# A change to a kernel

A Trainium2 kernel in raw Bass. Each change is traced through the code before it is run; then its result is given, and at the end why.

## The inputs

From the reference program:

~~~python
D_MODEL = 1024
BATCH = 1
SEQ = 512
DEPTH = 1
DEC_BATCH = 8
DEC_SEQ = 16
PAST_LEN = 1024
CHUNK = 64
GLA_BLOCK = 16
EPS = 1e-6
SSD_HEADS = 16
SSD_HEAD_DIM = 64
SSD_INNER = SSD_HEADS * SSD_HEAD_DIM
SSD_GROUPS = 2
SSD_STATE = 128
SSD_CONV = 4
SSD_CONV_DIM = SSD_INNER + 2 * SSD_GROUPS * SSD_STATE
GLA_HEADS = 4
GLA_DK = 128
GLA_DV = 256
GLA_RANK = 16
GLA_TAU = 16.0
ML_HEADS = 4
ML_DK = 256
ML_DV = 256
ML_INNER = ML_HEADS * ML_DV
FFN_HIDDEN = -(-8 * D_MODEL // (3 * 256)) * 256
IN_SPLITS = (SSD_INNER, SSD_CONV_DIM, SSD_HEADS,
             GLA_HEADS * GLA_DK, GLA_HEADS * GLA_DK, GLA_HEADS * GLA_DV,
             GLA_HEADS * GLA_DV, GLA_RANK,
             ML_HEADS * ML_DK, ML_HEADS * ML_DK, ML_INNER,
             ML_HEADS, ML_HEADS, ML_INNER,
             3 * D_MODEL)
IN_DIM = sum(IN_SPLITS)
kernel_name = 'gated_parallel_ssd_gla_mlstm_stream_step'
~~~

The reference program's inputs, by name, type and shape:

~~~text
x_prompt: float32 [1, 512, 1024]
x_sample: float32 [8, 16, 1024]
c_prompt: float32 [1, 1024]
c_sample: float32 [8, 1024]
state_ssd_conv: float32 [1, 8, 3, 1536]
state_ssd: float32 [1, 8, 16, 64, 128]
state_gla: float32 [1, 8, 4, 128, 256]
state_mlstm_c: float32 [1, 8, 4, 256, 256]
state_mlstm_n: float32 [1, 8, 4, 256]
state_mlstm_m: float32 [1, 8, 4]
w_ada: float32 [1, 1024, 6144]
b_ada: float32 [1, 6144]
g_pre_mix: float32 [1, 1024]
g_post_mix: float32 [1, 1024]
g_pre_ffn: float32 [1, 1024]
g_post_ffn: float32 [1, 1024]
w_in: float32 [1, 1024, 12840]
ssd_conv_w: float32 [1, 4, 1536]
ssd_conv_b: float32 [1, 1536]
ssd_dt_bias: float32 [1, 16]
ssd_a_log: float32 [1, 16]
ssd_d: float32 [1, 16]
ssd_norm: float32 [1, 1024]
gla_w_gate: float32 [1, 16, 512]
gla_b_gate: float32 [1, 512]
gla_norm: float32 [1, 1024]
ml_b_i: float32 [1, 4]
ml_b_f: float32 [1, 4]
ml_b_o: float32 [1, 1024]
ml_norm: float32 [1, 1024]
b_branch: float32 [1, 3072]
w_br_ssd: float32 [1, 1024, 1024]
w_br_gla: float32 [1, 1024, 1024]
w_br_ml: float32 [1, 1024, 1024]
w_out: float32 [1, 1024, 1024]
w_ffn_gate: float32 [1, 1024, 2816]
w_ffn_up: float32 [1, 1024, 2816]
w_ffn_down: float32 [1, 2816, 1024]
~~~

## The kernel

This version passes the check below. Parts that the changes do not touch are left out, as marked.

~~~python
from contextlib import ExitStack
import numpy as np
import concourse.bass as bass
from concourse import mybir
F32 = mybir.dt.float32
F32R = mybir.dt.float32r
BF16 = mybir.dt.bfloat16
ALU = mybir.AluOpType
ACT = mybir.ActivationFunctionType
AX = mybir.AxisListType.X
P = 128
D = 1024
KT = D // P
SEQ, DEC_B, DEC_S = 512, 8, 16
T = SEQ + DEC_B * DEC_S
NT = T // P
# ... lines 17 to 20 left out
XBC = 1536
# ... lines 22 to 104 left out
ADA_FIRST = 2 * D // CB
ADA_ALL = 6 * D // CB
QUADS = 4
# ... lines 108 to 110 left out
        last = nc.tensor.matmul(acc[j * 32:(j + 1) * 32, :], c_t[:, k, :], w[:, j * CB:(j + 1) * CB],
                                start=(k == 0), stop=(k == KT - 1))
# ... lines 113 to 151 left out
class Projection:
# ... lines 153 to 158 left out
        E = m.sem
# ... lines 160 to 195 left out
        self.blocks, self.free_at, held, at = {}, {}, [None] * 8, None
# ... lines 197 to 254 left out
        before = [k for k in range(n) if self.slot[k] == s]
# ... lines 256 to 277 left out
    def split_lo(self, dve, n, q):
# ... lines 279 to 283 left out
        self.nc.vector.tensor_tensor(lo[:, k, 0:w], raw[:, k, 0:w], hi[:, k, 0:w].bitcast(F32), ALU.subtract
# ... lines 285 to 287 left out
    def block_source(self, n, q):
        if self.chunks[n].how == "down":
            return self.raw[:, self.slot[n]].rearrange("p (k c) w -> p k (c w)", k=2)[:, q, :]
        if q == 2:
            return self.ffn.s1[:].rearrange("p (k c) -> p k c", k=4)
# ... lines 293 to 297 left out
    def block_hi(self, act, n, q):
# ... lines 299 to 301 left out
        if self.chunks[n].how == "wino":
            self.ffn.summed(act, n, q)
        self.nc.scalar.activation(self.block(self.hi, n, q), self.block_source(n, q), ACT.Copy).then_inc(self.hi_done, 1)
    def block_lo(self, dve, n, q):
        if self.chunks[n].how == "wino":
            self.ffn.sum(dve, n, q)
        dve.wait_ge(self.hi_done, self.index[n, q] + 1)
        self.nc.vector.tensor_tensor(self.block(self.lo, n, q), self.block_source(n, q),
                                     self.block(self.hi, n, q).bitcast(F32), ALU.subtract).then_inc(self.lo_done, 1)
# ... lines 311 to 315 left out
    def multiply(self, pe, u):
# ... lines 317 to 326 left out
        if c.how == "down":
            return self.ffn.multiply(pe, self.nth[u], n, x, self.out(u), self.acc_full)
        if c.how == "wino":
            return self.ffn.multiply_quarter(pe, n, x, self.out(u)[:, 0:HALF], self.acc_full)
# ... lines 331 to 362 left out
    def act_unit(self, act, u):
# ... lines 364 to 370 left out
        if u >= 2:
            self.act_store(act, u - 2)
            if self.units[u - 2][1] == 6 and self.how(u - 2) == "wino":
                self.ffn.split_hi(act, 2 * self.chunks[self.units[u - 2][0]].dst + 1, self.units[u - 2][0], 2)
# ... lines 375 to 403 left out
        elif c.how == "wino":
            self.ffn.act_quarter(act, u, n, x, acc[:, 0:HALF], read)
        elif c.how == "up" and x % 2 == 0:
            act.wait_ge(self.acc_full, u + 1)
            self.ffn.gate(act, self.nth[u] // 2, acc[:, 0:HALF], read)
    def act_late(self, act, u):
# ... lines 410 to 416 left out
        elif how == "up" and self.units[u][1] % 2 == 1:
            self.ffn.split_hi(act, self.nth[u] // 2, *self.units[u])
        elif how == "wino" and self.units[u][1] == 6:
            n = self.units[u][0]
            self.ffn.split_hi(act, 2 * self.chunks[n].dst, n, 0)
# ... lines 422 to 436 left out
    def dve_unit(self, dve, u):
# ... lines 438 to 458 left out
        elif c.how == "up" and x % 2 == 1:
            dve.wait_ge(self.acc_full, u + 1)
            self.ffn.up(dve, self.nth[u] // 2, acc[:, 0:HALF], read)
        elif c.how == "wino":
            self.dve_late(dve, u - 1)
            self.dve_last(dve, u - 2)
            self.ffn.dve_quarter(dve, u, n, x, acc[:, 0:HALF], read)
        elif c.how == "down":
            self.dve_late(dve, u - 1)
            self.dve_last(dve, u - 2)
            self.ffn.add(dve, u, self.nth[u], x, acc, read)
        if u and c.how not in ("wino", "down"):
            self.dve_late(dve, u - 1)
    def dve_late(self, dve, u):
# ... lines 473 to 475 left out
        elif how == "up" and self.units[u][1] % 2 == 1:
            self.ffn.split_lo(dve, self.nth[u] // 2, *self.units[u])
    def dve_last(self, dve, u):
        n, x = self.units[u]
        if self.how(u) == "wino" and x == 6:
            for half in range(2):
                self.ffn.split_lo(dve, 2 * self.chunks[n].dst + half, n, 2 * half)
# ... lines 483 to 516 left out
class Head(Stage):
# ... lines 518 to 528 left out
        self.bias, self.rows = m.sb("bias", [P, CB]), m.sb("rows", [P, CB])
# ... lines 530 to 536 left out
        E = self.m.sem
# ... lines 538 to 555 left out
    def act_start(self, act):
        E, nc = self.m.sem, self.nc
        act.wait_ge(E("c_in"), 32)
        nc.scalar.activation(self.c_silu[:], self.c_rows[:], ACT.Silu).then_inc(E("silu"), 1)
        for t in range(NT + 1):
# ... lines 561 to 564 left out
            if t:
                for q in range(2):
                    act.wait_ge(E("tr"), 2 * (t - 1) + q + 1)
                    nc.scalar.activation(self.xt[:, 4 * q:4 * q + 4, (t - 1) * P:t * P],
                                         self.mx[:, 2 * ((t - 1) % 2) + q, :].rearrange("p (k c) -> p k c", k=4), ACT.Copy
                                         ).then_inc(E("turned"), 1)
# ... lines 571 to 573 left out
        for part, k in self.ORDER:
# ... lines 575 to 586 left out
        E, nc, stat = self.m.sem, self.nc, self.stat
# ... lines 588 to 595 left out
    def dve_start(self, dve):
        E, nc = self.m.sem, self.nc
# ... lines 598 to 608 left out
        nc.vector.tensor_tensor(self.rows[:], self.proj.acc[:, 1], self.bias[:], ALU.add).then_inc(E("rows"), 1)
# ... lines 610 to 621 left out
        for n, (part, k) in enumerate(self.ORDER):
# ... lines 623 to 634 left out
            nc.vector.tensor_tensor(self.lo[at], self.xt[at], self.hi[at].bitcast(F32), ALU.subtract).then_inc(E("lo"), 1)
# ... lines 636 to 643 left out
    def pe_start(self, pe):
        E, nc = self.m.sem, self.nc
# ... lines 646 to 651 left out
        for t in range(NT):
            pe.wait_ge(E("xs"), t + 1)
            for q in range(2):
                if t >= 2:
                    pe.wait_ge(E("turned"), 2 * (t - 2) + q + 1)
# ... lines 657 to 667 left out
        pe.wait_ge(E("turned"), 2 * NT)
# ... lines 669 to 680 left out
class Convolution(Stage):
# ... lines 682 to 684 left out
    STEPS = [("conv", c) for c in range(XBC // P + 2)]
# ... lines 686 to 690 left out
        self.rows, self.bias_rows = early_rows[0:NR, 0:XBC], early_rows[0:8 * KT, XBC:XBC + P]
# ... lines 692 to 699 left out
        E = m.sem
# ... lines 701 to 784 left out
        at = self.bank(c) * 512
# ... lines 786 to 795 left out
        at = self.bank(c) * 512
# ... lines 797 to 818 left out
class Ssd(Stage):
# ... lines 820 to 822 left out
    STEPS = ([("prep", k) for k in (0, 4, 1, 2, 3)]
# ... lines 824 to 852 left out
        rows = lambda ap: ap.rearrange("(c a) (g j h) q n -> a g c (h q) j n", a=2, g=G, h=2)
# ... lines 854 to 863 left out
        E = self.m.sem
# ... lines 865 to 874 left out
        E = self.m.sem
# ... lines 876 to 878 left out
        E, kind = self.m.sem, step[0]
# ... lines 880 to 913 left out
        E, nc = self.m.sem, self.nc
# ... lines 915 to 925 left out
        E, i, g = self.m.sem, gi // 2, gi % 2
# ... lines 927 to 931 left out
        E, nc, sm, kind = self.m.sem, self.nc, self.sm, step[0]
# ... lines 933 to 980 left out
        E, i = self.m.sem, qi // 4
# ... lines 982 to 984 left out
        for part, da in enumerate((self.da_hi[:].bitcast(F32), self.da_lo[:])):
# ... lines 986 to 988 left out
        E = self.m.sem
# ... lines 990 to 995 left out
        part = self.w[:, g, 4 * half:4 * half + 4, :]
# ... lines 997 to 999 left out
        E, i, g = self.m.sem, gi // 2, gi % 2
# ... lines 1001 to 1005 left out
        E, i, g = self.m.sem, gi // 2, gi % 2
# ... lines 1007 to 1014 left out
        E, i, g = self.m.sem, gi // 2, gi % 2
# ... lines 1016 to 1020 left out
        E, i, g = self.m.sem, gi // 2, gi % 2
# ... lines 1022 to 1027 left out
        E = self.m.sem
# ... lines 1029 to 1033 left out
    def dve(self, dve, step):
        E, nc, sm, kind = self.m.sem, self.nc, self.sm, step[0]
# ... lines 1036 to 1043 left out
        elif step == ("prep", 4):
# ... lines 1045 to 1054 left out
            nc.vector.tensor_tensor(self.da_lo[:], sm[:, self.DA], self.da_hi[:].bitcast(F32), ALU.subtract)
# ... lines 1056 to 1066 left out
        elif step == ("prep", 2):
            dve.wait_ge(E("last"), 1)
            nc.vector.tensor_tensor(sm[:, self.TA], self.sums(1), sm[:, self.AC], ALU.subtract).then_inc(E("tail"), 1)
# ... lines 1070 to 1126 left out
        E, nc = self.m.sem, self.nc
# ... lines 1128 to 1137 left out
        E, nc, sq = self.m.sem, self.nc, self.sq[:, i % 2]
# ... lines 1139 to 1143 left out
        E, kind = self.m.sem, step[0]
# ... lines 1145 to 1155 left out
        E, nc = self.m.sem, self.nc
# ... lines 1157 to 1164 left out
        for part in range(2):
# ... lines 1166 to 1168 left out
        E, i, g = self.m.sem, gi // 2, gi % 2
# ... lines 1170 to 1181 left out
        E, nc, sm, kind = self.m.sem, self.nc, self.sm, step[0]
# ... lines 1183 to 1276 left out
class Gla(Stage):
# ... lines 1278 to 1281 left out
    STEPS = ([("gate", k) for k in range(3)] + [("ln", 0)]
# ... lines 1283 to 1305 left out
        rows = lambda ap: ap.rearrange("(c a) h k v -> a h k c v", a=2)
# ... lines 1307 to 1323 left out
        E = self.m.sem
# ... lines 1325 to 1329 left out
        E, s, tok = self.m.sem, i % 2, slice(i * P, (i + 1) * P)
# ... lines 1331 to 1335 left out
        E, s, tok = self.m.sem, i % 2, slice(i * P, (i + 1) * P)
# ... lines 1337 to 1345 left out
        E = self.m.sem
# ... lines 1347 to 1349 left out
        E, kind = self.m.sem, step[0]
# ... lines 1351 to 1386 left out
        E = self.m.sem
# ... lines 1388 to 1394 left out
        E, nc, kind = self.m.sem, self.nc, step[0]
# ... lines 1396 to 1433 left out
        E, nc, sq = self.m.sem, self.nc, self.sq
# ... lines 1435 to 1438 left out
    def pool(self, pool, step):
        E, nc, kind, W = self.m.sem, self.nc, step[0], self.W
        if kind == "tile":
            for i, t in self.active(step):
                n = self.NL[i]
                if t <= n + 1:
# ... lines 1445 to 1450 left out
                    if t < n:
# ... lines 1452 to 1454 left out
                        nc.gpsimd.tensor_tensor(e[:, :, 0, :], r, b[:, :, 0, :], ALU.subtract)
                        nc.gpsimd.tensor_tensor(e[:, :, 1, :], b[:, :, 1, :], r, ALU.subtract)
                    elif t == n:
                        nc.gpsimd.tensor_copy(e, bc)
                    else:
# ... lines 1460 to 1462 left out
                        nc.gpsimd.tensor_tensor(self.flat(e).rearrange("p (n w) -> p n w", w=w), end, b, ALU.subtract)
# ... lines 1464 to 1469 left out
        E, nc, n = self.m.sem, self.nc, self.NL[i]
# ... lines 1471 to 1490 left out
        E, nc, n = self.m.sem, self.nc, self.NL[i]
# ... lines 1492 to 1502 left out
        E = self.m.sem
# ... lines 1504 to 1513 left out
    def dve(self, dve, step):
        E, nc, kind, H = self.m.sem, self.nc, step[0], self.H
# ... lines 1516 to 1524 left out
        elif kind == "ln":
            for t in range(NT):
                dve.wait_ge(E("ln"), t + 1)
                nc.vector.scalar_tensor_tensor(self.la[:, t], self.la[:, t], 0.0, self.tmp_la[:, t], ALU.min,
                                               ALU.subtract).then_inc(E("la"), 1)
# ... lines 1530 to 1575 left out
        E, nc, kind, H, V = self.m.sem, self.nc, step[0], self.H, self.V
# ... lines 1577 to 1604 left out
        E, nc, n, H = self.m.sem, self.nc, self.NL[i], self.H
# ... lines 1606 to 1661 left out
class Mlstm(Stage):
# ... lines 1663 to 1668 left out
    STEPS = ([("gate", 0), ("gate", 1)]
# ... lines 1670 to 1700 left out
        rows = lambda ap: ap.rearrange("(c e) h (a p) k -> e h c p a k", e=2, p=P)
        self.c_rows, self.c_new_rows = rows(c_in), rows(out_sample[0])
    def over(self, eng):
        E = self.m.sem
# ... lines 1705 to 1710 left out
        E, s, tok = self.m.sem, i % 2, slice(i * P, (i + 1) * P)
# ... lines 1712 to 1715 left out
        E = self.m.sem
# ... lines 1717 to 1729 left out
        E = self.m.sem
# ... lines 1731 to 1733 left out
        E, kind, H = self.m.sem, step[0], self.H
# ... lines 1735 to 1784 left out
        E = self.m.sem
# ... lines 1786 to 1793 left out
        E, nc, kind, H = self.m.sem, self.nc, step[0], self.H
# ... lines 1795 to 1857 left out
        E, nc, sq = self.m.sem, self.nc, self.sq
# ... lines 1859 to 1871 left out
        E, nc, sm = self.m.sem, self.nc, self.sm[:, i % 2]
# ... lines 1873 to 1887 left out
        E = self.m.sem
# ... lines 1889 to 1897 left out
    def dve(self, dve, step):
        E, nc, kind, H = self.m.sem, self.nc, step[0], self.H
        if step == ("gate", 0):
# ... lines 1901 to 1910 left out
            nc.vector.scalar_tensor_tensor(self.gt[:, :, H:2 * H], self.gt[:, :, H:2 * H], 0.0, self.gt2[:, 2], ALU.min,
                                           ALU.subtract).then_inc(E("lf"), 1)
        elif step == ("gate", 1):
# ... lines 1914 to 1916 left out
            nc.vector.tensor_tensor(self.u[:], self.gt[:, :, 0:H], sums, ALU.subtract)
            dve.drain().then_inc(E("u"), 1)
        elif kind == "src":
# ... lines 1920 to 1928 left out
            nc.vector.tensor_tensor(sm[:, self.WI, :], sm[:, self.MI, :], sm[:, self.G, :], ALU.subtract)
            nc.vector.tensor_scalar(sm[:, self.F, :], sm[:, self.G, :], -1.0, None, ALU.mult)
            dve.drain().then_inc(E("neg_g"), 1)
        elif kind == "wts":
# ... lines 1933 to 1937 left out
            nc.vector.tensor_tensor(ends[:, 2, :], ends[:, 0, :], ends[:, 1, :], ALU.subtract)
# ... lines 1939 to 2020 left out
        E, nc, kind, H, mx = self.m.sem, self.nc, step[0], self.H, self.mx
# ... lines 2022 to 2158 left out
class AdaRest(Stage):
    NG = (ADA_ALL - ADA_FIRST) // QUADS
    NB = 4
    STEPS = [("ada", n) for n in range((ADA_ALL - ADA_FIRST) // QUADS * KT)] + [("cols", 0)]
# ... lines 2163 to 2168 left out
        self.rows = m.sb("rows", [P, self.NG, CB])
# ... lines 2170 to 2201 left out
    def turned(self, h):
        return self.mx[:, 5 * (1 - h), 256:512].rearrange("p (a k s) -> p a k s", a=2, s=32)
    def quad(self, part, k):
        at = D + part * D + k * P
        return at // QW, (at % QW) // CB, at % CB
    def pe(self, pe, step):
        if step[0] == "cols":
            pe.wait_ge(self.row_done, self.NG)
            for part in range(2):
                if part:
                    pe.wait_ge(self.m.sem("cols_tr"), 1)
                for k in range(KT):
                    g, j, c = self.quad(part, k)
                    rows = slice(32 * j, 32 * j + 32)
                    self.nc.tensor.transpose(self.turned(k // 4)[:, part, k % 4], self.rows[rows, g, c:c + P],
# ... lines 2217 to 2224 left out
    def dve(self, dve, step):
        if step[0] == "cols":
            dve.wait_ge(self.m.sem("cols_tr"), 2)
            for h in range(2):
                k, cols = slice(4 * h, 4 * h + 4), self.turned(h)[:, :, :, 0:NSTREAM]
# ... lines 2230 to 2244 left out
class Small(Stage):
    STEPS = [("small", 0)]
# ... lines 2247 to 2267 left out
class Merge(Stage):
    NB, RING = 3, 4
    STEPS = [("rows", i, t) for i in range(3) for t in range(NT)]
# ... lines 2271 to 2286 left out
        E = self.m.sem
# ... lines 2288 to 2292 left out
        E = self.m.sem
# ... lines 2294 to 2308 left out
        E = self.m.sem
# ... lines 2310 to 2324 left out
        E = self.m.sem
# ... lines 2326 to 2334 left out
    def dve(self, dve, step):
        E = self.m.sem
# ... lines 2337 to 2339 left out
        for k in range(KT):
            at = (slice(None), k, slice(t * P, (t + 1) * P))
            last = self.nc.vector.scalar_tensor_tensor(self.yt[i][1][at],
                                                       self.mx[:, 2 * (n % 2) + k // 4, (k % 4) * P:(k % 4 + 1) * P],
                                                       self.norm_cols[:, i * KT + k:i * KT + k + 1],
                                                       self.yt[i][0][at].bitcast(F32), ALU.mult, ALU.subtract)
# ... lines 2346 to 2353 left out
        E, nc = self.m.sem, self.nc
        i, c = nth // 16, nth % 16
        at = (slice(None), c // 2, slice((c % 2) * HALF, (c % 2 + 1) * HALF))
# ... lines 2357 to 2368 left out
        at = (slice(None), c // 2, slice((c % 2) * HALF, (c % 2 + 1) * HALF))
        return self.acts[0][at], self.acts[1][at], self.merged[at]
    def split_hi(self, act, nth):
        E = self.m.sem
# ... lines 2373 to 2376 left out
    def split_lo(self, dve, nth):
        E = self.m.sem
        hi, lo, src = self.split(nth)
        dve.wait_ge(E("m_hi"), nth - 32 + 1)
        self.nc.vector.tensor_tensor(lo, src, hi.bitcast(F32), ALU.subtract).then_inc(E("m_lo"), 1)
class Norm(Stage):
    STEPS = [(k, t) for t in range(NT) for k in ("root", "sum", "scale", "turn")]
# ... lines 2384 to 2406 left out
    def load_res(self, sp, t):
        E = self.m.sem
        if t:
            sp.wait_ge(E("x1"), t)
        sp.dma_start(self.res[:], self.x_rows(t)).then_inc(E("res_in"), 16)
    def sp(self, sp, step):
        E, (kind, t) = self.m.sem, step
# ... lines 2414 to 2416 left out
        elif kind == "sum":
            if t + 1 < NT:
                self.load_res(sp, t + 1)
            else:
                sp.wait_ge(E("x1"), NT)
# ... lines 2422 to 2431 left out
    def act(self, act, step):
        E, nc, (kind, t) = self.m.sem, self.nc, step
        if kind == "root":
            act.drain()
            nc.scalar.activation(self.junk[:], self.mix[:, t % 2], ACT.Square, accum_out=self.stat[:, t, 0:1])
            act.drain().then_inc(E("squared"), 1)
        elif kind == "sum":
            act.wait_ge(E("x1"), t + 1)
            nc.scalar.activation(self.junk[:], self.mix[:, t % 2], ACT.Square, accum_out=self.stat[:, t, 3:4])
            act.drain().then_inc(E("squared"), 1)
        elif kind == "turn":
            for q in range(2):
                act.wait_ge(E("moved"), 2 * t + q + 1)
                nc.scalar.activation(self.acts[0][:, 4 * q:4 * q + 4, t * P:(t + 1) * P],
                                     self.part(t, q), ACT.Copy).then_inc(E("hi"), 1)
    def part(self, t, q):
        return self.yf[:, 4 * q:4 * q + 4, t * P:(t + 1) * P]
    def pool(self, pool, step):
        E, nc, (kind, t) = self.m.sem, self.nc, step
        if step == ("root", 0):
            pool.wait_ge(self.proj.merge.m.sem("m_lo"), 16)
            nc.gpsimd.memset(self.power[:], -0.5)
            pool.drain()
        if kind in ("root", "sum"):
            a, eps = (0, 4 * EPS) if kind == "root" else (3, EPS)
            pool.wait_ge(E("squared"), 2 * t + (kind == "sum") + 1)
            nc.gpsimd.tensor_scalar(self.stat[:, t, a + 1:a + 2], self.stat[:, t, a:a + 1], 1.0 / D, eps, ALU.mult, ALU.add)
            pool.drain()
            nc.gpsimd.tensor_tensor(self.stat[:, t, a + 2:a + 3], self.stat[:, t, a + 1:a + 2], self.power[:], ALU.pow
                                    ).then_inc(E("root"), 1)
    def dve(self, dve, step):
        E, nc, (kind, t) = self.m.sem, self.nc, step
        if kind == "sum":
            if t == 0:
                dve.wait_ge(self.proj.mo_bias_in, 64)
                for v in range(2):
                    nc.vector.tensor_tensor(self.gate[:, v], self.gate[:, v], self.g_rows[:], ALU.mult)
                dve.drain()
            mix = self.mix[:, t % 2]
            dve.wait_ge(E("root"), 2 * t + 1)
            nc.vector.scalar_tensor_tensor(mix, mix, self.stat[:, t, 2:3], self.gate[:, 0 if t < NPT else 1], ALU.mult,
                                           ALU.mult)
            dve.drain()
            dve.wait_ge(E("res_in"), 16 * (t + 1))
            nc.vector.tensor_tensor(mix, mix, self.res[:], ALU.add).then_inc(E("x1"), 1)
        elif kind == "scale":
            dve.wait_ge(E("root"), 2 * t + 2)
            if t:
                dve.wait_ge(E("tr"), 2 * t)
            nc.vector.tensor_scalar(self.h[:], self.mix[:, t % 2], self.stat[:, t, 5:6], None, ALU.mult).then_inc(E("h"), 1)
        elif kind == "turn":
            n = 1 if t < NPT else DEC_B
            s = slice(0, 1) if t < NPT else slice(1, NSTREAM)
            split = lambda ap: ap.rearrange("p (k s c) -> p k s c", k=4, s=n)
            own = lambda q: self.part(t, q).rearrange("p k (s c) -> p k s c", s=n)
            wide = lambda part, q: self.mod_cols[:, part, 4 * q:4 * q + 4, s].unsqueeze(3).to_broadcast([P, 4, n, P // n])
            for q in range(2):
                dve.wait_ge(E("tr"), 2 * t + q + 1)
                nc.vector.tensor_tensor(own(q), split(self.mx[:, 2 * (t % 2) + q, :]), wide(1, q), ALU.mult
                                        ).then_inc(E("tr_read"), 1)
                dve.drain()
                nc.vector.tensor_tensor(own(q), own(q), wide(0, q), ALU.add
                                        ).then_inc(E("moved"), 1)
            for q in range(2):
                at = (slice(None), slice(4 * q, 4 * q + 4), slice(t * P, (t + 1) * P))
                dve.wait_ge(E("hi"), 2 * t + q + 1)
                nc.vector.tensor_tensor(self.acts[1][at], self.part(t, q),
                                        self.acts[0][at].bitcast(F32), ALU.subtract).then_inc(E("lo"), 1)
    def pe(self, pe, step):
        E, nc, (kind, t) = self.m.sem, self.nc, step
        if kind != "turn":
            return
        pe.wait_ge(E("h"), t + 1)
        for q in range(2):
            if t >= 2:
                pe.wait_ge(E("tr_read"), 2 * (t - 2) + q + 1)
            for k in range(4):
                last = nc.tensor.transpose(self.mx[:, 2 * (t % 2) + q, k * P:(k + 1) * P],
                                           self.h[:, (4 * q + k) * P:(4 * q + k + 1) * P], self.ident)
            last.then_inc(E("tr"), 1)
    def ready(self, pe, x):
# ... lines 2513 to 2519 stand in the diff
    def __init__(self, nc, m, norm, mod, g_post, y_rows, proj):
        self.nc, self.m, self.norm, self.mod, self.g_post, self.y_rows, self.proj = nc, m, norm, mod, g_post, y_rows, proj
        proj.read += [m.sem("read%d" % b) for b in range(2, 8)]
        self.t_hi, self.t_lo = m.sb("t_hi", [P, 4, 4, HALF], F32R), m.sb("t_lo", [P, 4, 4, HALF], F32R)
        self.total = m.sb("total", [P, NT, D])
        self.fs, self.s1, self.temps = (proj.f0, norm.f1), proj.s1, norm.temps
        self.sg, self.f = norm.sg, proj.mo_bias[:, 0:2 * HALF].rearrange("p (s t) -> p s t", s=2)
        spare = [c for c in proj.chunks if c.how == "down"][-2]
        self.spare = proj.chunks.index(spare)
        self.gate_rows = proj.raw[:, proj.slot[self.spare]].rearrange("p (v k) c -> p v (k c)", v=2)
        self.gp = norm.h
        raw = proj.raw[:, 1 - proj.slot[self.spare]].rearrange("p (v k) c -> p v (k c)", v=2)
        yf, temps = norm.yf[:].rearrange("p k t -> p (k t)"), self.temps[:].rearrange("p a c -> p (a c)")
        self.x1 = [yf[:, 0:D], yf[:, D:2 * D], raw[:, 0], raw[:, 1], temps[:, 8 * HALF - D:]]
    def over(self, eng):
        pass
    def sp(self, sp, step):
        if step[0] == "start":
            self.sp_start(sp)
        elif step[0] == "x1":
            self.norm.x1_stored(sp, NT)
            sp.wait_ge(self.proj.acc_full, self.proj.first[self.spare + 1] + 1)
            for t in range(NT):
                sp.dma_start(self.x1[t], self.norm.x1_rows[t * P:(t + 1) * P, :]).then_inc(self.m.sem("x1_in%d" % t), 16)
        elif step[0] == "last":
            self.sp_tile(sp, step[1])
    def gate(self, act, k, acc, read):
        E = self.m.sem
        if k >= 2:
            act.wait_ge(E("product"), k - 1)
        self.nc.scalar.activation(self.sg[:, k % 2], acc, ACT.Silu).then_inc(read, 1)
        act.drain().then_inc(E("silu"), 1)
    def up(self, dve, k, acc, read):
        E = self.m.sem
        dve.wait_ge(E("silu"), k + 1)
        if k >= 2:
            dve.wait_ge(E("f_hi"), k - 1)
        self.nc.vector.tensor_tensor(self.f[:, k % 2], acc, self.sg[:, k % 2], ALU.mult).then_inc(read, 1)
        dve.drain().then_inc(E("product"), 1)
    def place(self, part, n, x):
        j = self.proj.chunks[n].dst
        half = x // 2
        return self.fs[(j // 2) % 2][:, part, j % 2, half * HALF:(half + 1) * HALF]
    def product(self, k, n, x):
        return self.f[:, k % 2] if self.proj.chunks[n].how == "up" else self.temps[:, self.F1 if x // 2 else self.F0]
    def split_hi(self, act, k, n, x):
        E = self.m.sem
        j = self.proj.chunks[n].dst
        act.wait_ge(E("product"), k + 1)
        if j == 2:
            act.wait_ge(E("t_lo"), 4)
        if j >= 4:
            act.wait_ge(E("down"), 10 * (j // 2 - 1))
        self.nc.scalar.activation(self.place(0, n, x), self.product(k, n, x), ACT.Copy).then_inc(E("f_hi"), 1)
    def split_lo(self, dve, k, n, x):
        E = self.m.sem
        dve.wait_ge(E("f_hi"), k + 1)
        self.nc.vector.tensor_tensor(self.place(1, n, x), self.product(k, n, x), self.place(0, n, x).bitcast(F32),
                                     ALU.subtract).then_inc(E("f_lo"), 1)
    def sum(self, dve, n, q):
        E, nc, proj = self.m.sem, self.nc, self.proj
        X = lambda i, l: proj.quarter(n, i, l)
        if q == 0:
            dve.wait_ge(proj.loaded[proj.slot[n]], proj.load_count[n])
            nc.vector.tensor_tensor(proj.block_source(n, 2), X(1, 0), X(1, 1), ALU.add).then_inc(E("sums"), 1)
            dve.drain()
            nc.vector.tensor_tensor(X(1, 0), X(0, 0), X(1, 0), ALU.subtract).then_inc(E("sums"), 1)
        elif q == 3:
            dve.drain()
            nc.vector.tensor_tensor(X(0, 0), X(1, 1), X(1, 0), ALU.subtract).then_inc(E("sums"), 1)
        elif q == 4:
            dve.drain()
            nc.vector.tensor_tensor(X(0, 1), X(0, 1), X(0, 0), ALU.subtract).then_inc(E("sums"), 1)
    def summed(self, act, n, q):
        made = {2: 1, 4: 3, 5: 4, 6: 4}.get(q)
        if made:
            act.wait_ge(self.m.sem("sums"), 4 * (self.proj.chunks[n].dst - self.FIRST) + made)
    def multiply_quarter(self, pe, n, x, out, acc_full):
        nc, (hi, lo) = self.nc, self.norm.acts
        whi, wlo = self.proj.block(self.proj.hi, n, x), self.proj.block(self.proj.lo, n, x)
# ... lines 2600 to 2604 left out
        else:
            part = {2: 0, 4: 2, 6: 1, 3: 3}[x]
            pe.wait_ge(self.m.sem("t_lo"), part + 1)
            ahi, alo = self.t_hi[:, part], self.t_lo[:, part]
# ... lines 2609 to 2613 left out
    def act_quarter(self, act, u, n, x, acc, read):
        E, nc, w = self.m.sem, self.nc, self.proj.chunks[n].dst - self.FIRST
        if x == 1:
            if w:
                act.wait_ge(E("quarter"), 3 * (w - 1) + 2)
            else:
                act.wait_ge(E("t_lo"), 4)
# ... lines 2621 to 2630 left out
        E, nc, proj, w = self.m.sem, self.nc, self.proj, self.proj.chunks[n].dst - self.FIRST
        bank, free = lambda q: proj.unit_out(n, q), lambda q: proj.read[WINO_BANK[q]]
        add = lambda out, a, b: nc.vector.tensor_tensor(self.temps[:, out], a, self.temps[:, b], ALU.add)
        if x == 1:
            dve.wait_ge(free(1), proj.rank[u] + 1)
            add(self.G0, bank(0), self.P1).then_inc(free(0), 1)
            dve.drain().then_inc(E("quarter"), 1)
        elif x == 4:
            dve.wait_ge(proj.acc_full, u + 1)
            add(self.U, bank(4), self.P1).then_inc(free(4), 1)
            dve.drain().then_inc(E("quarter"), 1)
            add(self.W, bank(2), self.U)
            dve.drain()
        elif x == 5:
            dve.wait_ge(proj.acc_full, u + 1)
            add(self.G1, bank(5), self.W).then_inc(free(5), 1)
            dve.drain().then_inc(E("quarter"), 1)
        elif x == 6:
            dve.wait_ge(proj.acc_full, u + 1)
            add(self.V, bank(6), self.U).then_inc(free(6), 1)
            dve.drain()
            add(self.F0, bank(3), self.V).then_inc(free(3), 1)
            add(self.F1, bank(2), self.V).then_inc(free(2), 1)
            dve.drain()
            for half in range(2):
                dve.wait_ge(E("silu"), 2 * (w + self.FIRST) + half + 1)
                f = self.temps[:, self.F0 + half]
                nc.vector.tensor_tensor(f, f, self.temps[:, self.G0 + half], ALU.mult)
                dve.drain().then_inc(E("product"), 1)
    def multiply(self, pe, nth, n, x, out, acc_full):
        E, nc = self.m.sem, self.nc
        i, t, c = nth // 10, x // 2, x % 2
        pe.wait_ge(E("f_lo"), 4 * (i + 1))
        tok, col = slice(t * P, (t + 1) * P), slice(c * CB, (c + 1) * CB)
        f = self.fs[i % 2]
        for k in range(2):
            whi, wlo = (self.proj.block(part, n, k)[:, col] for part in (self.proj.hi, self.proj.lo))
            held = x < self.HELD
            nc.tensor.matmul(out, f[:, 0, k, tok], wlo, start=(k == 0 and not (held and i)), stop=False)
            nc.tensor.matmul(out, f[:, 1, k, tok], whi, start=False, stop=False)
            last = nc.tensor.matmul(out, f[:, 0, k, tok], whi, start=False,
                                    stop=(k == 1 and (not held or i == self.NG // 2 - 1)))
        last.then_inc(acc_full, 1)
    def add(self, dve, u, nth, x, acc, read):
        E, nc = self.m.sem, self.nc
        if nth == 0:
            self.norm.x1_stored(dve, NT)
        final = nth >= self.NG // 2 * 10 - 10
        part = self.total[:, x // 2, (x % 2) * CB:(x % 2 + 1) * CB]
        if x < self.HELD and not final:
            return
        dve.wait_ge(self.proj.acc_full, u + 1)
        if x < self.HELD:
            nc.vector.tensor_copy(part, acc).then_inc(read, 1)
        elif nth < 10:
            nc.vector.tensor_copy(part, acc).then_inc(read, 1)
        else:
            nc.vector.tensor_tensor(part, part, acc, ALU.add).then_inc(read, 1)
        if x == 9:
            dve.drain().then_inc(E("down"), 10)
        if final:
            dve.drain().then_inc(E("tile"), 1)
            if x % 2 == 1:
                self.gated(dve, x // 2)
    def pe(self, pe, step):
        pass
    def sp_start(self, sp):
        E = self.m.sem
        sp.wait_ge(self.proj.lo_done, self.proj.index[self.spare, 1] + 1)
        sp.dma_start(self.gp[:], rows_of(self.g_post, P)).then_inc(E("gate_in"), 16)
        for v in range(2):
            load_modulation(sp, self.gate_rows[:, v, :], self.mod, 5, E("gate_in"), v == 1)
    def dve_start(self, dve):
        dve.wait_ge(self.m.sem("gate_in"), 48)
        for v in range(2):
            self.nc.vector.tensor_tensor(self.gate_rows[:, v], self.gate_rows[:, v], self.gp[:], ALU.mult)
        dve.drain()
    T_PARTS = ((0, 0), (0, 1), (1, 1), (1, 0))
    def t_part(self, k):
        l, half = self.T_PARTS[k]
# ... lines 2711 to 2729 stand in the diff
        if step[0] != "last":
            return
        t = step[1]
        E, nc, stat = self.m.sem, self.nc, self.norm.stat
        for c in range(2):
            col = slice(c * CB, (c + 1) * CB)
            act.wait_ge(E("tile"), 2 * t + c + 1)
            nc.scalar.activation(self.temps[:].rearrange("p a c -> p (a c)")[:, col], self.total[:, t, col], ACT.Square, scale=D ** -0.5,
                                 accum_out=stat[:, t, c:c + 1])
            act.drain().then_inc(E("squared"), 1)
    def pool(self, pool, step):
        if step[0] != "last":
            return
        t = step[1]
        E, nc, stat = self.m.sem, self.nc, self.norm.stat
        pool.wait_ge(E("squared"), 2 * t + 1)
        nc.gpsimd.tensor_scalar(stat[:, t, 3:4], stat[:, t, 0:1], 1.0, EPS, ALU.mult, ALU.add)
        pool.drain()
        pool.wait_ge(E("squared"), 2 * t + 2)
        nc.gpsimd.tensor_tensor(stat[:, t, 4:5], stat[:, t, 3:4], stat[:, t, 1:2], ALU.add)
        pool.drain()
        nc.gpsimd.tensor_tensor(stat[:, t, 2:3], stat[:, t, 4:5], self.norm.power[:], ALU.pow).then_inc(E("root"), 1)
    def dve(self, dve, step):
        t = step[1]
        E, nc, y = self.m.sem, self.nc, self.total[:, t]
        if step[0] == "turned":
            return self.dve_turned(dve, t)
        if step[0] == "rows":
            return self.dve_start(dve)
        if step[0] != "last":
            return
        dve.wait_ge(E("root"), t + 1)
        dve.wait_ge(E("x1_in%d" % t), 16)
        for c in range(2):
            col = slice(c * CB, (c + 1) * CB)
            nc.vector.scalar_tensor_tensor(y[:, col], self.slot(t)[:, col], self.norm.stat[:, t, 2:3],
                                           self.x1[t][:, col], ALU.mult, ALU.add).then_inc(E("y"), 1)
    def slot(self, t):
        return self.norm.junk[:] if t % 2 else self.gp[:]
    def gated(self, dve, t):
        if t >= 2:
            dve.wait_ge(self.m.sem("y"), 2 * (t - 1))
        self.nc.vector.tensor_tensor(self.slot(t), self.total[:, t], self.gate_rows[:, 0 if t < NPT else 1], ALU.mult)
        dve.drain()
    def sp_tile(self, sp, t):
        E = self.m.sem
        for c in range(2):
            col = slice(c * CB, (c + 1) * CB)
            sp.wait_ge(E("y"), 2 * t + c + 1)
            sp.dma_start(self.y_rows(t)[:, col], self.total[:, t, col]).then_inc(E("stored"), 16)
def spread(plan, stage, steps, units):
    done = 0
    for n, u in enumerate(units):
        plan.append((None, u))
        upto = (n + 1) * len(steps) // len(units)
        plan += [(stage, step) for step in steps[done:upto]]
        done = upto
def lead(plan, stage, units):
    for n, u in enumerate(units):
        plan.append((None, u))
        if n == len(units) - 3:
            plan.append((stage, "early"))
def layer(nc, products, consts, masks, act_hi, act_lo, proj, a, outs, c_t, mod, scratch, shared, x_rows, y_rows):
    pt, pm, gt, ys = scratch
    small_cm, small_tm, br_bias, norm_cols, g_cols, mod_cols, pre_cols, mods, table, x, xt, early_rows = shared
    sems = Ctx(nc, products, "mx_")
    mx = products.enter_context(nc.psum_tensor("mx", [P, 6, 512], F32))
    first = lambda how, k=0: proj.first[[n for n, c in enumerate(proj.chunks) if c.how == how][k]]
    u_small, u_z = first("small"), first("silu_tm")
    u_qk, u_gv = first("copy_cm"), first("copy_tm")
    u_gr, u_mq = u_gv + 20, first("copy_cm", 4)
    u_mv, u_mo, u_br, u_merge, u_out = first("copy_tm", 4), first("bias_tm"), first("gate_cm"), first("merge"), first("out")
    u_up = first("up")
    where = {}
    def landed(kinds, last, name):
        def wait(sp):
            proj.landed(sp, kinds, last)
            assert where["u"] >= last + 1, (name, where["u"], last)
        return wait
    with ExitStack() as keep:
        early, opening = SharedSems(sems, "shared", 68), SharedSems(sems, "opening", 40)
        late, last, second = early.again(), early.again(), opening.again()
        area = lambda stack, tag, shared=None, single=(): Area(nc, stack, sems, tag, shared, single)
        k = area(keep, "kp_")
        x_tm, b_tm, bc_cm = k.sb("x_tm", [P, NT, D]), k.sb("b_tm", [P, NT, 2 * SSD_N]), k.sb("bc_cm", [P, 4, T])
        with ExitStack() as own:
            conv = Convolution(nc, area(own, "cv_", early), consts, mx, (x_tm, b_tm, bc_cm, br_bias, norm_cols, g_cols, pre_cols),
                               (a["b_branch"][0], a["ssd_norm"][0], a["gla_norm"][0], a["ml_norm"][0],
                                a["g_pre_ffn"][0], a["g_pre_mix"][0]),
                               (a["state_ssd_conv"][0].rearrange("b r n -> (b r) n"), a["ssd_conv_w"][0],
                                a["ssd_conv_b"][0]), (outs[2][0, 0], outs[8][0]),
                               early_rows, proj.mo_bias[:, 4 * P:4 * P + Convolution.NC * Convolution.NR].rearrange(
                                   "p (c r) -> p c r", c=Convolution.NC))
            ada = AdaRest(nc, area(own, "ar_", early), consts, mx, c_t, a["w_ada"], a["b_ada"], mod, mod_cols, g_cols,
                          opening.handles[-2:])
            small = Small(nc, area(own, "sl_", early), consts, mx, small_cm, small_tm, u_small + 1, proj)
        with ExitStack() as own:
            ssd = Ssd(nc, area(own, "ss_", early, ("st_out",)), consts, masks, mx, (x_tm, b_tm, bc_cm), small_tm, pm,
                      (a["ssd_dt_bias"][0], a["ssd_a_log"][0], a["ssd_d"][0]), a["state_ssd"][0], outs[3][0, 0],
                      outs[9][0], ys[0], landed(("tm",), u_z + 20, "z"))
    with ExitStack() as own:
        gla = Gla(nc, area(own, "gl_", second, ("s_out0", "s_out1", "s_out2", "s_out3")), consts, mx, small_cm, pt, pm, a["gla_w_gate"][0], a["gla_b_gate"][0],
                  a["state_gla"][0], outs[4][0, 0], outs[10][0], ys[1], landed(("tm", "cm"), u_gv + 20, "gv"),
                  landed(("tm",), u_gr + 20, "gr"))
    with ExitStack() as own:
        mlstm = Mlstm(nc, area(own, "ml_", late, ("pc_out", "c_out0", "c_out1", "c_out2")), consts, masks, mx, small_tm, pt, pm, a["ml_b_i"][0], a["ml_b_f"][0],
                      a["state_mlstm_c"][0], a["state_mlstm_n"][0], a["state_mlstm_m"][0], [o[0, 0] for o in outs[5:8]],
                      [o[0] for o in outs[11:14]], ys[2], landed(("tm", "cm"), u_mv + 20, "mv"),
                      landed(("tm",), u_mo + 20, "mo"))
    with ExitStack() as own:
        merge = Merge(nc, area(own, "mg_"), consts, mx, ys, gt, norm_cols, (act_hi, act_lo), proj, u_merge)
    with ExitStack() as own:
        area(own, "no_").sb("yt", [P, 2, KT, T])
        norm = Norm(nc, area(own, "no_", last), consts, mx, mod, a["g_post_mix"][0], x_rows, mod_cols, (act_hi, act_lo),
                    proj, ys[0])
    with ExitStack() as own:
        ffn = Ffn(nc, area(own, "ff_", last, ("stored",)), norm, mod, a["g_post_ffn"][0], y_rows, proj)
    with ExitStack() as own:
        head = Head(nc, area(own, "hd_", opening), consts, mx, proj, conv, (act_hi, act_lo), c_t, table, masks(None),
                    a["table"], (a["c_prompt"], a["c_sample"]), x_rows, a["w_ada"], a["b_ada"], mods,
                    proj.mo_bias[:, 0:4 * P].rearrange("p (j c) -> p j c", c=P), x, xt)
    conv.PREV = ada.PREV = (head,)
    ssd.PREV, gla.PREV, mlstm.PREV, merge.PREV, norm.PREV = (conv, ada, small), (ssd,), (gla,), (mlstm,), (merge,)
    proj.mo_bias_in = sems.sem("mo_bias")
    proj.head, proj.conv, proj.merge, proj.norm, proj.ffn, proj.mx = head, conv, merge, norm, ffn, mx
    plan = [(ada, "early")]
    for u in range(u_z):
        plan.append((None, u))
        n, x = proj.units[u]
        if proj.how(u) == "conv" and x % 2:
            plan.append((conv, conv.STEPS[proj.chunks[n].dst + x // 2]))
        if 5 <= u < 22:
            plan.append((ada, ada.STEPS[u - 5]))
    n_conv = sum(s is conv for s, _ in plan)
    rest = conv.STEPS[n_conv:]
    for k, s in enumerate(rest):
        plan += [(None, u_z + k), (conv, s)]
    plan.append((small, small.STEPS[0]))
    u_ssd = u_z + len(rest)
    split = ssd.STEPS.index(("b", 0, 0)) + 1
    spread(plan, ssd, ssd.STEPS[:split], range(u_ssd, u_qk + 2))
    spread(plan, ssd, ssd.STEPS[split:], range(u_qk + 2, u_gr - 1))
    lead(plan, gla, range(u_gr - 1, u_gr + 4))
    spread(plan, gla, gla.STEPS, range(u_gr + 4, u_mo - 1))
    split = mlstm.STEPS.index(("head", 0, 3)) + 1
    lead(plan, mlstm, range(u_mo - 1, u_mo + 4))
    spread(plan, mlstm, mlstm.STEPS[:split], range(u_mo + 4, u_br + 2))
    spread(plan, mlstm, mlstm.STEPS[split:], range(u_br + 2, u_merge - 12))
    lead(plan, merge, range(u_merge - 12, u_merge - 8))
    spread(plan, merge, merge.STEPS[:NT], range(u_merge - 8, u_merge))
    spread(plan, merge, merge.STEPS[NT:2 * NT], range(u_merge, u_merge + 14))
    spread(plan, merge, [], range(u_merge + 14, u_merge + 16))
    spread(plan, merge, merge.STEPS[2 * NT:], range(u_merge + 16, u_merge + 30))
    spread(plan, merge, [], range(u_merge + 30, u_out))
    for u in range(u_out, len(proj.units)):
        plan.append((None, u))
        v = u - u_out - 3
        plan += [(norm, s) for k, s in enumerate(norm.STEPS) if v == 4 * (k // 4) + k % 4]
# ... lines 2888 to 2894 stand in the diff
    early_starts = [s for s, x in plan if x == "early"]
    def enter(eng, stage):
        stage.begin(eng)
        if stage in (mlstm, norm):
            eng.wait_ge(sems.sem("cleared"), 1 if stage is mlstm else 2)
    def turn(eng, stage, step, go):
        if step == stage.STEPS[0]:
            enter(eng, stage)
        go(eng, step)
    def recycle(pool, stage):
        stage.begin(pool)
        for sem in early.handles:
            pool.sem_clear(sem)
        pool.drain().then_inc(sems.sem("cleared"), 1)
    def close(eng, stage, step):
        if step == stage.STEPS[-1]:
            stage.end(eng)
    with nc.Block() as block:
        @block.scalar
        def _(act):
            head.act_start(act)
            for stage, x in plan:
                if stage is None:
                    proj.act_unit(act, x)
                elif x != "early":
                    turn(act, stage, x, stage.act)
                    close(act, stage, x)
        @block.vector
        def _(dve):
            head.dve_start(dve)
            for stage, x in plan:
                if stage is None:
                    proj.dve_unit(dve, x)
                elif x != "early":
                    turn(dve, stage, x, stage.dve)
                    close(dve, stage, x)
        @block.gpsimd
        def _(pool):
            head.pool_start(pool)
            for stage, x in plan:
                if x == "early":
                    if stage is mlstm:
                        recycle(pool, stage)
                elif stage is not None:
                    if stage is ssd and x == stage.STEPS[0]:
                        stage.begin(pool)
                        for sem in opening.handles:
                            pool.sem_clear(sem)
                        pool.drain()
                    if stage is norm and x == stage.STEPS[0]:
                        recycle(pool, stage)
                        for sem in opening.handles:
                            pool.sem_clear(sem)
                        pool.drain()
                    turn(pool, stage, x, stage.pool)
                    close(pool, stage, x)
        @block.tensor
        def _(pe):
            head.pe_start(pe)
            for stage, x in plan:
                if stage is None:
                    proj.multiply(pe, x)
                elif x != "early":
                    turn(pe, stage, x, stage.pe)
                    close(pe, stage, x)
        @block.sync
        def _(sp):
            head.sp_start(sp)
            for stage, x in plan:
                if stage is None:
                    where["u"] = x
                    proj.sp_unit(sp, x)
                else:
                    if x == "early":
                        enter(sp, stage)
                        stage.sp(sp, stage.STEPS[0])
                        if stage is ada:
                            continue
                    elif x != stage.STEPS[0] or stage not in early_starts:
                        turn(sp, stage, x, stage.sp)
                    if stage is merge and x == merge.STEPS[NT]:
# ... lines 2976 to 2978 left out
            sp.wait_ge(ffn.m.sem("stored"), 32 * NT)
# ... lines 2980 to 2999 left out
    at, pairs = {}, FF // P
# ... lines 3001 to 3006 left out
        rows = a["w_ffn_down"][0][2 * i * P:2 * (i + 1) * P, :].rearrange("(k p) n -> p k n", p=P)
# ... lines 3008 to 3080 left out
~~~

## The check

Each version is built for the chip and then run in the instruction-level simulator with its race detector on. The run must end, and the outputs must be finite and agree with the reference within bounds. A version can fail by a data race, a semaphore race, a deadlock, NaN or inf, wrong values, a read of memory that it has not written, or a refusal by the build. The simulator fills memory that was never written with NaN and refuses most reads of bytes that still belong to an earlier tile.

## Change 1, to the kernel above

~~~diff
--- before.py
+++ after.py
@@ -2513,7 +2513,7 @@
         pe.wait_ge(self.m.sem("lo"), 2 * 3 if x // 2 == 0 else 2 * NT)
 class Ffn(Stage):
     NG = FF // P
-    STEPS = [("turned", k) for k in range(4)] + [("start", 0), ("rows", 0), ("x1", 0)] + [("last", t) for t in range(NT)]
+    STEPS = [("turned", k) for k in range(5)] + [("start", 0), ("rows", 0), ("x1", 0)] + [("last", t) for t in range(NT)]
     FIRST = 3
     P1, U, V, W, G0, G1, F0, F1 = range(8)
     HELD = 3
@@ -2711,19 +2711,23 @@
         return self.norm.yf[:, 4 * l:4 * l + 4, half * HALF:(half + 1) * HALF]
     def act_turned(self, act, k):
         E = self.m.sem
+        if k == 4:
+            return
         act.wait_ge(self.proj.acc_full, self.proj.first[self.proj.first_of("up")])
         act.wait_ge(E("t"), k + 1)
         self.nc.scalar.activation(self.t_hi[:, k], self.t_part(k), ACT.Copy).then_inc(E("t_hi"), 1)
     def dve_turned(self, dve, k):
         E, part = self.m.sem, self.t_part
-        a, b = ((1, 0), (2, 1), (2, 0), (3, 2))[k]
         if k == 0:
             dve.wait_ge(self.norm.m.sem("hi"), 2 * NT)
-        dve.drain()
-        self.nc.vector.tensor_tensor(part(k), part(a), part(b), ALU.subtract).then_inc(E("t"), 1)
-        dve.wait_ge(E("t_hi"), k + 1)
-        self.nc.vector.tensor_tensor(self.t_lo[:, k], part(k), self.t_hi[:, k].bitcast(F32), ALU.subtract
-                                     ).then_inc(E("t_lo"), 1)
+        if k < 4:
+            a, b = ((1, 0), (2, 1), (2, 0), (3, 2))[k]
+            dve.drain()
+            self.nc.vector.tensor_tensor(part(k), part(a), part(b), ALU.subtract).then_inc(E("t"), 1)
+        if k:
+            dve.wait_ge(E("t_hi"), k)
+            self.nc.vector.tensor_tensor(self.t_lo[:, k - 1], part(k - 1), self.t_hi[:, k - 1].bitcast(F32), ALU.subtract
+                                         ).then_inc(E("t_lo"), 1)
     def act(self, act, step):
         if step[0] == "turned":
             return self.act_turned(act, step[1])
@@ -2888,7 +2892,7 @@
         v = u - len(proj.units) + 10
         at = {"turned": u_up, "start": proj.first[ffn.spare] + 1, "rows": proj.first[ffn.spare] + 6,
               "x1": proj.first[ffn.spare + 1]}
-        plan += [(ffn, s) for s in ffn.STEPS if (v == min(2 * s[1] + 3, 9) if s[0] == "last" else u == at[s[0]] + ((3, 4, 6, 8)[s[1]] if s[0] == "turned" else 0))]
+        plan += [(ffn, s) for s in ffn.STEPS if (v == min(2 * s[1] + 3, 9) if s[0] == "last" else u == at[s[0]] + ((3, 4, 6, 8, 9)[s[1]] if s[0] == "turned" else 0))]
     assert [u for s, u in plan if s is None] == list(range(len(proj.units)))
     for stage in (conv, ada, small, ssd, gla, mlstm, merge, norm, ffn):
         assert [x for s, x in plan if s is stage and x != "early"] == list(stage.STEPS), stage
~~~

### Trace

1. The diff, in order.
 - `STEPS` gets a fifth `("turned", 4)`.
 - `act_turned` returns at once for k == 4.
 - `dve_turned`: the subtract into `part(k)` in `norm.yf`, with its `drain` and the increment of "t", runs only for k < 4. The `t_lo` subtract moves one step later: at step k it handles index k-1 and waits `t_hi >= k`.
 - The plan offset tuple becomes (3, 4, 6, 8, 9), so the new step sits after unit u_up+9.
 - No new tensor, PSUM bank or semaphore appears.

2. Indices of the new step. `dve` evaluates `self.total[:, t]` with t = step[1] before it dispatches. For ("turned", 4) that is index 4. `total` is [P, NT, D] with NT = (512 + 128) / 128 = 5, so index 4 is legal. `(3, 4, 6, 8, 9)[4]` exists. `self.t_lo[:, k - 1]` reaches 3 in a dimension of size 4. In k == 4 the tuple with a, b is not indexed.

3. Dispatch of ("turned", 4) elsewhere. `act` goes to `act_turned` and returns. `pool` returns for anything but "last". `pe` is `pass`. `sp` matches none of start, x1, last. `turn` calls `enter` only for STEPS[0], which is still ("turned", 0). The assertion on plan order sees 0, 1, 2, 3, 4 at u_up+3, 4, 6, 8, 9 and "start" after them, at the later spare down chunk. This closes.

4. DVE by hand, with parts 0..3 as disjoint quarters of `yf` from `T_PARTS`.
 - Step 0: drain, part0 = part1 - part0, t = 1. No `t_lo`.
 - Step 1: drain, part1 = part2 - part1, t = 2; wait t_hi >= 1; t_lo[0] = part0 - t_hi[0].
 - Step 2: drain, part2 = part2 - part0, t = 3; wait t_hi >= 2; t_lo[1] from part1.
 - Step 3: drain, part3 = part3 - part2, t = 4; wait t_hi >= 3; t_lo[2] from part2.
 - Step 4: wait t_hi >= 4; t_lo[3] from part3.
 All four low parts are made, with "t_lo" at 1, 2, 3, 4 in index order.

5. Is part(k-1) overwritten before its delayed read? Step k writes part(k) alone, and k differs from k-1. No later step writes an earlier part. Values are therefore the same as in the old order. The operands of the subtracts also match the old ones: step 2 reads the new part0 and the old part2, step 3 reads the new part2.

6. Ordering of same-engine write and read. The Trainium skill's VectorE page warns that a same-engine read after a write is not safe by the pipeline flush alone. Steps 1 to 3 start with a drain, after which the previous part is complete. Step 4 has no drain, and part3 was written in step 3. The wait `t_hi >= 4` closes it: ACT's fourth increment follows ACT's `wait_ge(E("t"), 4)`, and "t" reaches 4 on completion of the write of part3.

7. Cross-engine accesses. ACT reads part(k) after t >= k+1. DVE may now write part(k+1) while ACT reads part(k), which are disjoint. In step 3 DVE reads part2, as ACT may too; these two reads of `yf`, which is in SBUF, do not race. The first write of t_lo[0] still follows t_hi >= 1, and so ACT's wait on `acc_full` for the units before "up".

8. Readers of `t_lo`. PE waits `t_lo >= part + 1` in `multiply_quarter`: parts 0, 2, 1, 3 need 1, 3, 2, 4. The increment meeting part+1 is still the write of t_lo[part], so the meaning of the count is unchanged. Only DVE increments it.

9. Reuse of storage guarded by the count. `split_hi` for j == 2 waits `t_lo >= 4` before writing `fs[1]` = `norm.f1`, and `act_quarter` at x == 1 waits the same before `temps`. The fourth increment is still the last read of `yf` by the turned code, and ACT's t_hi reads precede it. DVE's own write to `fs[1]` in `split_lo` waits f_hi >= k+1, which follows. The x1 loads into `yf` start only after the spare down chunk.

10. Can the later t_lo = 4 deadlock? The up chunks are dst 0, 1, 2 with four units each, u_up to u_up+11. The wino product index 2·(w+3) confirms six earlier products. The first j == 2 `split_hi` is k = 4, called for unit u_up+9 and needing product 5 and t_lo 4. DVE makes product 5 in unit u_up+9, then runs step 4 after that unit.

11. What DVE needs to get there includes silu 5 from ACT's gate at unit u_up+8, f_hi >= 3 from k = 2 with j = 0, which has no t_lo wait, and t_hi >= 4 from ACT step 3 right after unit u_up+8. ACT issues all of these before the split for k = 4. DVE's `split_lo` for k = 4 waits f_hi 5 only in `dve_late(u - 1)` at unit u_up+10, after step 4. No cycle appears.

12. One remaining link: block work inside `dve_unit(u_up+8)` waits `hi_done`. Whether ACT issues that block before its `act_late` for unit u_up+9 lies in left-out lines. With ACT's late work delayed one unit, as on DVE, it would be. The printed lines show no opposite order.

13. Wino units begin at u_up+22, beyond the new step, so their `t_lo` waits are satisfiable by earlier DVE work.

14. Forecast: a one-step software pipeline with unchanged values and counts. The riskiest new access is the drainless read of part3 in step 4, closed by `dve.wait_ge(E("t_hi"), k)` through ACT's wait on "t". The residual risk is a deadlock around the j == 2 `split_hi`.

Verdict before the run: it passes the check (chance of passing: 90 in 100).

### Result

The version passed the check. It also gave the right result on a Trainium2 chip.

## Why change 1 passed

A near version deadlocked:

~~~text
DeadlockException: Deadlock detected!
simulate(): machine quiescent with 9 timeline(s) still parked — deadlock:
  Core 0: ACT waits for DVE, DVE waits for ACT.
  Core 0: ACT is stuck at I-2570 (Activation, kernel.py:2573): mx_shared19 (Sem138) is 3 and must be >= 4. DVE I-6067 (TensorTensor, kernel.py:2729) would add 1, but comes 1 instruction after I-6065, where DVE is stuck.
  Core 0: DVE is stuck at I-6065 (TensorTensor, kernel.py:2577): mx_shared15 (Sem134) is 4 and must be >= 5. ACT I-2570 (Activation, kernel.py:2573) would add 1, but ACT is stuck at it; 39 more instructions would add to it.
[cut]
~~~

From that version to this one:

~~~diff
--- before.py
+++ after.py
@@ -2893,5 +2893,5 @@
         at = {"turned": u_up, "start": proj.first[ffn.spare] + 1, "rows": proj.first[ffn.spare] + 6,
               "x1": proj.first[ffn.spare + 1]}
-        plan += [(ffn, s) for s in ffn.STEPS if (v == min(2 * s[1] + 3, 9) if s[0] == "last" else u == at[s[0]] + ((3, 4, 6, 8, 10)[s[1]] if s[0] == "turned" else 0))]
+        plan += [(ffn, s) for s in ffn.STEPS if (v == min(2 * s[1] + 3, 9) if s[0] == "last" else u == at[s[0]] + ((3, 4, 6, 8, 9)[s[1]] if s[0] == "turned" else 0))]
     assert [u for s, u in plan if s is None] == list(range(len(proj.units)))
     for stage in (conv, ada, small, ssd, gla, mlstm, merge, norm, ffn):
~~~

The change moves each `t_lo` subtract one step later, so the last one, `self.t_lo[:, 3]`, runs only in the added step ("turned", 4). Its place in the plan is the fragile point.

On ACT, `split_hi` for product 4 (`dst` 2) meets `if j == 2: act.wait_ge(E("t_lo"), 4)`. On DVE, `split_lo` for the same product waits `f_hi >= 5`, and `dve_late(dve, u - 1)` issues it in unit u_up+10. The offset 9 puts the fourth `t_lo` increment on the DVE queue before that unit, so ACT is released, adds to `f_hi`, and `split_lo` goes on.

The near version has 10 instead. Its message shows the inversion: ACT I-2570 waits for Sem138 at 3 to reach 4, and DVE I-6067 would supply it. I-6067 comes 1 instruction after I-6065, where DVE waits for Sem134 at 4 to reach 5, which ACT I-2570 would supply. By the counts, Sem138 is `t_lo` and Sem134 is `f_hi`. The rule, from code and message, is that a queue blocked on a wait never reaches its later increment.

Data stay right because step k writes only `part(k)`. In the last step `t_hi >= 4` implies ACT saw `t` at 4, so `part(3)` has landed without a drain.

The trace in hindsight. Steps 10 and 11 decided it: product 4 needs `t_lo` 4, and DVE's "`split_lo` for k = 4 waits f_hi 5 only in `dve_late(u - 1)` at unit u_up+10, after step 4". The near run stops on that very pair, with values 3 of 4 and 4 of 5. Step 6 closed the drainless read correctly.

Steps 10 and 13 took the unit layout (four units per up chunk, wino from u_up+22) from partly left-out lines, and step 12 left the block work on `hi_done` open. The pass settles step 12's doubt about a deadlock for this plan; the near message fits the placing of product 4 at u_up+9. The chip run gave the right result as well.

To carry over. When a software pipeline delays an increment by one step, list each wait on its final count and place the added last step, in the producer's queue, before any instruction that waits on what the blocked engine must supply.
